# A change to a kernel

A Trainium2 kernel in raw Bass. Each change is traced through the code before it is run; then its result is given, and at the end why.

## The inputs

From the reference program:

~~~python
D_MODEL = 1024
BATCH = 1
SEQ = 256
DEPTH = 2
N_MIXERS = 2
N_A = (DEPTH + N_MIXERS - 1) // N_MIXERS
N_B = DEPTH // N_MIXERS
RWKV_HEAD = 64
RWKV_HEADS = D_MODEL // RWKV_HEAD
D_DECAY_LORA = max(32, int(round(1.8 * D_MODEL ** 0.5 / 32)) * 32)
D_AAA_LORA = max(32, int(round(1.8 * D_MODEL ** 0.5 / 32)) * 32)
D_MV_LORA = max(32, int(round(1.3 * D_MODEL ** 0.5 / 32)) * 32)
D_GATE_LORA = max(32, int(round(0.6 * D_MODEL ** 0.8 / 32)) * 32)
GN_EPS = RWKV_HEAD * 1e-5
ATT_HEADS = 16
ATT_HEAD_DIM = D_MODEL // ATT_HEADS
KV_LATENT = 128
IDX_HEADS = 8
IDX_DIM = 64
TOPK_MAX = 256
TOPK_DIV = 4
Q_BLOCK = 128
DSA_PROJ = ATT_HEADS * ATT_HEAD_DIM + KV_LATENT + IDX_HEADS * IDX_DIM + IDX_DIM + IDX_HEADS
REL_BUCKETS = 32
REL_MAX_DIST = 128
FFN_HIDDEN = -(-8 * D_MODEL // (3 * 256)) * 256
DEEPNORM_ALPHA = (2 * DEPTH) ** 0.25
DEEPNORM_BETA = (8 * DEPTH) ** -0.25
LN_EPS = 1e-5
DEPTH_2 = 4
N_MIXERS_2 = 3
N_FOX_LAYERS = (DEPTH_2 + 2) // 3
def setup_inputs(seed=0):
    out = dict(first_inputs(seed))
    for name, value in second_inputs(seed + 1).items():
        if name != "x":
            out[name + "_2"] = value
    return out
def setup_inputs(seed=0):
    import zlib
    import numpy as np
    out = dict(_drawn_inputs(seed))
    spreads = {}
    factors = {'rwkv_w1': 5.678,
     'rwkv_w2': 6.048,
     'rwkv_a1': 2.706,
     'rwkv_a2': 2.688,
     'rwkv_k_k': 5.525,
     'rwkv_k_a': 3.451,
     'rwkv_lnx_g': 4.338,
     'rwkv_lnx_b': 4.184,
     'dsa_kv_norm': 6.44,
     'fox_q_gain_2': 8.0,
     'fox_k_gain_2': 8.0,
     'gla_o_gain_2': 4.555,
     'gdn_o_gain_2': 5.702}
    for name, (base, spread) in spreads.items():
        noise = np.random.default_rng([zlib.crc32(name.encode()), seed]).standard_normal(out[name].shape)
        drawn = base * np.exp(spread * noise) if base else spread * noise
        out[name] = jnp.asarray(drawn.astype(out[name].dtype))
    for name, factor in factors.items():
        out[name] = (out[name] * factor).astype(out[name].dtype)
    return out
~~~

## The kernel

This version passes the check below. Parts that the changes do not touch are left out, as marked.

~~~python
from contextlib import ExitStack, contextmanager
import numpy as np
import concourse.bass as bass
from concourse import mybir
F32 = mybir.dt.float32
F32R = mybir.dt.float32r
U32 = mybir.dt.uint32
ALU = mybir.AluOpType
ACT = mybir.ActivationFunctionType
AX_X = mybir.AxisListType.X
P = 128
T = 256
NT = T // P
D = 1024
KD = D // P
COLS = 512
KG = 4
NRAW = 3
# ... lines 19 to 23 left out
RMS_EPS = 1e-6
# ... lines 25 to 58 left out
    where, at = {}, 0
# ... lines 60 to 64 left out
class Core:
    def __init__(self, nc, a, ctx):
        self.nc, self.a, self.ctx = nc, a, ctx
        self.names = 0
        _, self.where = constants()
# ... lines 70 to 72 left out
        self.at = base
        self.x = self.fixed("x_res", [P, NT, D])
        self.con = self.fixed("con", [P, ncon])
        self.cols = self.fixed("cols", [P, 384])
# ... lines 77 to 86 left out
        self.s1 = self.hth_at
        self.s2 = top
        self.ps = ctx.enter_context(nc.psum_tensor("ps", [P, 8, COLS], F32))
# ... lines 90 to 93 left out
        self.direct = ctx.enter_context(nc.semaphore("w_raw_used"))
        self.stored = ctx.enter_context(nc.semaphore("out_stored"))
        self.numbers, self.cleared = list(nc.free_semaphores), []
        self.chunks, self.jobs = [], {}
# ... lines 98 to 104 left out
    def place(self, name, shape, offset, dt=F32):
        n = int(np.prod(shape[1:])) * 4
        assert offset + n <= 229344, (name, offset, n)
        self.names += 1
        return self.nc.alloc_sbuf_tensor_at(f"{name}_{self.names}", shape, dt, offset=offset)
# ... lines 110 to 116 left out
    def c(self, name, rows=P):
        at, w = self.where[name]
        return self.con[0:rows, at:at + w]
    def plan(self, name, w, blocks, direct=False):
        ktot = w.shape[0] // P
        job = []
        for cols in blocks:
# ... lines 124 to 188 left out
        def sem(what):
            if what not in sems:
                sems[what] = nc.alloc_semaphore(f"{name}_{what}", num=self.numbers.pop(0))
            return sems[what]
# ... lines 193 to 199 left out
class Link:
    def __init__(self, eng, sem):
        self.eng, self.sem, self.n = eng, sem, 0
    def __call__(self, ins):
        self.n += 1
        ins.then_inc(self.sem, 1)
        self.eng.wait_ge(self.sem, self.n)
def bc_in(ap, n):
    return ap.unsqueeze(len(ap.shape)).broadcast_to([*ap.shape, n])
def bc_out(ap, n):
    return ap.unsqueeze(1).broadcast_to([ap.shape[0], n, *ap.shape[1:]])
MU, NORM_W, COND = 0, 48, 80
# ... lines 212 to 215 left out
    rows = core.place("rows", [P, 3, P], core.s0)
# ... lines 217 to 221 left out
                sp.dma_start(rows[at:at + src.shape[0], i, :], src).then_inc(sem("rows"), 16)
# ... lines 223 to 234 left out
        def _(pe):
            pe.wait_ge(sem("consts"), 16)
            pe.wait_ge(sem("rows"), 16 * 7)
            for i, n in enumerate((88, P, 96)):
                r = nc.tensor.transpose(core.ps[:, 0, i * P:i * P + n], rows[0:n, i, :], core.c("ident", n)[:, 0:n])
            r.then_inc(sem("turned"), 1)
        @block.scalar
        def _(act):
            act.wait_ge(sem("turned"), 1)
            for i, n in enumerate((88, P, 96)):
                nc.scalar.copy(core.cols[:, i * P:i * P + n], core.ps[:, 0, i * P:i * P + n]).then_inc(sem("cols"), 1)
            act.wait_ge(sem("cols"), 1)
            nc.scalar.activation(cs[:, :], core.cols[:, COND:COND + KD], ACT.Sigmoid).then_inc(sem("sig"), 1)
        @block.vector
        def _(dve):
            nc.vector.memset(core.condz[:, :, :], 0.0).then_inc(sem("zero"), 1)
            dve.wait_ge(sem("zero"), 1)
            dve.wait_ge(sem("sig"), 1)
            nc.vector.tensor_tensor(core.condz[:, :, 0], cs[:, :], core.cols[:, COND:COND + KD], ALU.mult).then_inc(sem("cond"), 1)
            dve.wait_ge(sem("cond"), 1)
class Ada:
    def __init__(self, core, at, items, banks):
        self.core, self.items, self.banks = core, items, banks
        self.part = [core.place("ada_part", [P, COLS], at + 2048 * i) for i in range(2)]
    def pe_sums(self, pe, sem, n):
        core, ps = self.core, self.core.ps
# ... lines 261 to 271 left out
        core, ps = self.core, self.core.ps
# ... lines 273 to 280 left out
        core = self.core
# ... lines 282 to 287 left out
        core = self.core
# ... lines 289 to 300 left out
        def _(sp):
            core.issue(sp, ada2[-1]["g"] + 1 + NRAW)
        @block.tensor
        def _(pe):
            for n in range(len(items)):
                ada.pe_sums(pe, sem, n)
                ada.pe_turn(pe, sem, n)
        @block.scalar
        def _(act):
            for n in range(len(items)):
                ada.act_part(act, sem, n)
        @block.vector
        def _(dve):
            for n in range(len(items)):
                ada.dve_cols(dve, sem, n)
def column(core, l, part):
    return core.modc[:, l, KD * part:KD * part + KD]
def stage_turn(core, name, src, scale, bias, full):
    nc, ps = core.nc, core.ps
    with core.stage(name) as (block, sem):
        @block.tensor
        def _(pe):
            for b in range(KD // 2):
                for j in range(2):
                    for t in range(NT):
                        k = 2 * b + j
                        r = nc.tensor.transpose(ps[:, b, j * T + t * P:j * T + t * P + P], src[:, t, k * P:k * P + P], core.c("ident"))
                r.then_inc(sem("pe"), 1)
        @block.scalar
        def _(act):
            for k in range(KD):
# ... lines 332 to 337 stand in the diff
        self.hi, self.lo = core.act_pair()
# ... lines 339 to 346 stand in the diff
            self.gs, self.bs, self.sc = st[:, 40:48], st[:, 48:56], st[:, 56:64]
    def sync(self, sp, sem):
        if self.kind == "ln":
            l, i = self.ln
            sp.dma_start(self.gb[:, 0, :], self.core.a["ln_g"][l, i:i + 1, :].broadcast_to([P, D])).then_inc(sem("gb"), 16)
            sp.dma_start(self.gb[:, 1, :], self.core.a["ln_b"][l, i:i + 1, :].broadcast_to([P, D])).then_inc(sem("gb"), 16)
    def pool(self, pool, sem):
        nc, core = self.core.nc, self.core
# ... lines 355 to 357 left out
        nc.gpsimd.tensor_tensor(self.rs, self.ve, core.c("mhalf")[:, 0:2], ALU.pow).then_inc(sem("rstd"), 1)
        if self.kind == "ln":
            pool.wait_ge(sem("xn"), NT)
            pool.wait_ge(sem("gb"), 32)
            for t in range(NT):
                nc.gpsimd.tensor_tensor(core.x[:, t, :], self.xn[:, t, :], self.gb[:, 0, :], ALU.mult).then_inc(sem("xg"), 1)
# ... lines 364 to 367 left out
        nc, core = self.core.nc, self.core
# ... lines 369 to 386 left out
            dve.wait_ge(sem("rstd"), 1)
# ... lines 388 to 393 left out
        nc, core = self.core.nc, self.core
# ... lines 395 to 398 left out
    def act_norm(self, act, sem):
        nc, core = self.core.nc, self.core
        if self.kind == "ln":
            act.wait_ge(sem("nm"), 1)
            act.wait_ge(sem("gs"), 3)
            for t in range(NT):
                nc.scalar.activation(self.xn[:, t, :], core.x[:, t, :], ACT.Identity, scale=self.rs[:, t:t + 1],
                                     bias=self.nm[:, t:t + 1]).then_inc(sem("xn"), 1)
        elif self.kind == "rms":
            act.wait_ge(sem("rstd"), 1)
            for t in range(NT):
                nc.scalar.activation(self.xn[:, t, :], core.x[:, t, :], ACT.Copy, scale=self.rs[:, t:t + 1]).then_inc(sem("xn"), 1)
    def pe(self, pe, sem):
        nc, core, ps = self.core.nc, self.core, self.core.ps
        frm = self.src if self.kind == "plain" else self.xn
        if self.kind != "plain":
            pe.wait_ge(sem("xn"), NT)
# ... lines 416 to 419 left out
                    r = nc.tensor.transpose(ps[:, 4 + b, j * T + t * P:j * T + t * P + P], frm[:, t, k * P:k * P + P], core.c("ident"))
            r.then_inc(sem("turn"), 1)
    def act_hi(self, act, sem, b):
        nc, ps = self.core.nc, self.core.ps
        act.wait_ge(sem("turn"), b + 1)
# ... lines 425 to 436 left out
        nc, ps = self.core.nc, self.core.ps
# ... lines 438 to 473 left out
def stage_project(core, name, src, evac, on, per_block=NT, side=None):
    nc = core.nc
    job = core.jobs[name]
    side = side or {}
    made = isinstance(src, Source)
    xh, xl = (src.hi, src.lo) if made else src
    chunks = [c for blk in job for c in blk]
    hi, lo = core.split_rings()
    ends = {blk[-1]["idx"]: n for n, blk in enumerate(job)}
    with core.stage(name) as (block, sem):
        def steady(eng, who, split, lead):
# ... lines 485 to 488 left out
            def take(n):
                if on == who:
                    eng.wait_ge(core.used, job[n][-1]["idx"] + 1)
                    evac(eng, n, lambda t: core.ps[:, 2 * (n % 2) + t, 0:job[n][0]["width"]], sem)
                if (who, n) in side:
                    side[who, n](eng, sem)
# ... lines 495 to 500 left out
                    due.append(ends[c["idx"]])
            for n in due:
                take(n)
        @block.sync
# ... lines 505 to 513 stand in the diff
                src.pe(pe, sem)
            for n, blk in enumerate(job):
                if n >= 2:
                    pe.wait_ge(sem("taken"), per_block * (n - 1))
                core.mm_block(pe, blk, hi, lo, xh, xl, lambda t: core.ps[:, 2 * (n % 2) + t, :],
                              src.ready(pe, sem) if made and n == 0 else None)
                if ("pe", n) in side:
                    side["pe", n](pe, sem)
        @block.scalar
        def _(act):
            steady(act, "act", lambda c: core.split_hi(act, hi, c),
                   (lambda split: src.act_lead(act, sem, split)) if made else None)
        @block.vector
        def _(dve):
            steady(dve, "dve", lambda c: core.split_lo(dve, hi, lo, c),
                   (lambda split: src.dve_lead(dve, sem, split)) if made else None)
        if made or ("pool", 0) in side:
            @block.gpsimd
            def _(pool):
                if made:
                    src.pool(pool, sem)
                if ("pool", 0) in side:
                    side["pool", 0](pool, sem)
def copy_out(core, dst):
    def evac(act, n, out, sem):
        for t in range(NT):
            core.nc.scalar.copy(dst(n, t), out(t)).then_inc(sem("taken"), 1)
    return evac
def residual_out(core, gated, at):
    nc = core.nc
    tmp = core.place("gy", [P, D // COLS, NT, COLS], at) if gated else None
    def evac(dve, n, out, sem):
        cols = slice(n * COLS, n * COLS + COLS)
        for t in range(NT):
            if not gated:
                nc.vector.tensor_tensor(core.x[:, t, cols], core.x[:, t, cols], out(t), ALU.add).then_inc(sem("taken"), 1)
            else:
                nc.vector.tensor_tensor(tmp[:, n, t, :], out(t), core.gates[:, cols], ALU.mult).then_inc(sem("taken"), 1)
        if gated:
            dve.wait_ge(sem("taken"), n * NT + NT)
# ... lines 554 to 556 left out
def stage_gate(core, l, part):
    nc, ps = core.nc, core.ps
    cols = column(core, l, part)
    with core.stage(f"gate{l}{part}") as (block, sem):
        @block.tensor
        def _(pe):
            for h in range(2):
                for j in range(4):
                    k = 4 * h + j
                    r = nc.tensor.matmul(ps[:, h, j * P:j * P + P], cols[:, k:k + 1].broadcast_to([P, P]), core.c("ident"), start=True, stop=True)
                r.then_inc(sem("mm"), 1)
        @block.scalar
        def _(act):
            for h in range(2):
                act.wait_ge(sem("mm"), h + 1)
                nc.scalar.copy(core.gates[:, h * COLS:h * COLS + COLS], ps[:, h, :]).then_inc(sem("gates"), 1)
def stage_ln(core, name, l, i):
    nc, a = core.nc, core.a
    gb = core.place("ln_gb", [P, 2, D], core.s0)
# ... lines 576 to 582 left out
        def _(sp):
            sp.dma_start(gb[:, 0, :], a["ln_g"][l, i:i + 1, :].broadcast_to([P, D])).then_inc(sem("gb"), 16)
            sp.dma_start(gb[:, 1, :], a["ln_b"][l, i:i + 1, :].broadcast_to([P, D])).then_inc(sem("gb"), 16)
        @block.gpsimd
        def _(pool):
            pool.wait_ge(sem("ve"), 2)
            nc.gpsimd.tensor_tensor(rs[:, :], ve[:, :], core.c("mhalf")[:, 0:2], ALU.pow).then_inc(sem("rstd"), 1)
# ... lines 590 to 599 left out
            dve.wait_ge(sem("rstd"), 1)
            dve.wait_ge(sem("gb"), 32)
# ... lines 602 to 608 left out
def stage_ffn_in(core, l, src, gh, gl, at):
    nc, ps = core.nc, core.ps
    job = core.jobs[f"ffn_in{l}"]
    chunks = [c for blk in job for c in blk]
# ... lines 613 to 616 left out
    with core.stage(f"ffn_in{l}") as (block, sem):
        @block.sync
        def _(sp):
            src.sync(sp, sem)
            core.issue(sp, chunks[-1]["g"] + 1 + NRAW)
        @block.gpsimd
        def _(pool):
            src.pool(pool, sem)
        def turn(pe, n):
# ... lines 626 to 692 left out
    at = core.s0 + 2 * 22528
    src = Source(core, "ln", at, ln=(l, 0), mod=(l, SH2, SC2))
# ... lines 695 to 699 left out
    core.at_end = True
    with core.stage("store") as (block, sem):
        @block.sync
        def _(sp):
            sp.dma_start(a["out"].rearrange("a (i p) d -> p (a i) d", p=P), core.x[:, :, :]).then_inc(core.stored, 16)
            sp.wait_ge(core.stored, 16)
# ... lines 706 to 718 left out
    nc, a, ps = core.nc, core.a, core.ps
    w1, a1, g1 = low_w
    job = [blk for n in "rkv" for blk in core.jobs[f"rwkv_{n}"]]
    chunks = [c for blk in job for c in blk]
# ... lines 723 to 726 left out
    part = [slice(q * KG, q * KG + KG) for q in range(2)]
# ... lines 728 to 742 left out
        def _(sp):
            core.issue(sp, NRAW)
            sp.dma_start(w1[:, :, :], a["rwkv_w1"][0].rearrange("(k p) n -> p k n", p=P)).then_inc(sem("low_w"), 16)
            sp.dma_start(a1[:, :, :], a["rwkv_a1"][0].rearrange("(k p) n -> p k n", p=P)).then_inc(sem("low_w"), 16)
            sp.dma_start(g1[:, :, :], a["rwkv_g1"][0].rearrange("(k p) n -> p k n", p=P)).then_inc(sem("low_w"), 16)
            core.issue(sp, chunks[-1]["g"] + 1 + NRAW)
            sp.wait_ge(sem("low_w"), 48)
        @block.tensor
        def _(pe):
            for n, blk in enumerate(job):
                if n >= 2:
                    pe.wait_ge(sem("taken"), NT * (n - 1))
                ready = (lambda k: pe.wait_ge(sem("xlo"), n // 2 * 2 + k // KG)) if n % 2 == 0 else None
                core.mm_block(pe, blk, hi, lo, xh, xl, lambda t: ps[:, 2 * (n % 2) + t, :], ready)
# ... lines 757 to 767 left out
                    nc.scalar.copy(dst, ps[:, 2 * (n % 2) + t, :]).then_inc(sem("taken"), 1)
# ... lines 769 to 787 left out
    nc, a, ps = core.nc, core.a, core.ps
    w1, a1, g1 = low_w
    kk, rows, st = w["kk"], w["rows"], w["st"]
    flat = lambda x: x[:, :, :].rearrange("p i d -> p (i d)")
    by_head = lambda x: x[:, :, :].rearrange("p i (h j) -> p (i h) j", j=64)
# ... lines 793 to 807 left out
                sp.dma_start(rows[:, i, :], a[n].broadcast_to([P, D])).then_inc(sem("rows"), 16)
# ... lines 809 to 817 left out
            nc.vector.memset(low[64:65, 0:2, 0, :], 1.0).then_inc(sem("ones"), 1)
# ... lines 819 to 827 left out
            dve.wait_ge(sem("rn"), 1)
# ... lines 829 to 840 left out
            pe.wait_ge(sem("ones"), 1)
# ... lines 842 to 874 left out
            pool.wait_ge(sem("rows"), 48)
            nc.gpsimd.tensor_tensor(kk[:, :, :], m.k[:, :, :], bc_out(rows[:, 0, :], NT), ALU.mult).then_inc(sem("kk"), 1)
            pool.wait_ge(sem("n2"), 3)
            nc.gpsimd.tensor_tensor(st[:, 32:64], st[:, 32:64], core.c("mhalf")[:, 0:32], ALU.pow).then_inc(sem("rn"), 1)
# ... lines 879 to 881 left out
    nc, a, ps = core.nc, core.a, core.ps
    kk, ep, en, ex, rows, st = w["kk"], w["ep"], w["en"], w["ex"], w["rows"], w["st"]
    R, K, A = m.r, m.k, m.a
    flat = lambda x: x[:, :, :].rearrange("p i d -> p (i d)")
    by_head = lambda x: x[:, :, :].rearrange("p i (h j) -> p (i h) j", j=64)
# ... lines 887 to 913 left out
        def _(pool):
            pool.wait_ge(sem("dve"), 1)
            nc.gpsimd.tensor_tensor(A[:, :, :], A[:, :, :], kk[:, :, :], ALU.mult).then_inc(sem("kka"), 1)
# ... lines 917 to 933 left out
    def __init__(self, core, at, upper=False):
        self.core, self.ps, self.upper = core, core.ps, upper
# ... lines 936 to 943 left out
    def pe(self, pe, sem, rnd, a_t, pause=None):
# ... lines 945 to 966 left out
    def act(self, act, sem, rnd, pause=None):
# ... lines 968 to 977 left out
    def dve(self, dve, sem, rnd, a_all, pause=None):
        nc, core = self.core.nc, self.core
# ... lines 980 to 983 left out
                nc.vector.tensor_copy(b[:, :, :], bc_out(core.c("ident"), 4)).then_inc(sem(f"inv_ok{g}"), 1)
# ... lines 985 to 1000 left out
def stage_rwkv_tile(core, m, w, t, items):
    nc, ps = core.nc, core.ps
    art, bt, kt, gram, rhs, sa, state = w["art"], w["bt"], w["kt"], w["gram"], w["rhs"], w["sa"], w["state"]
    inv = w["inv"]
    Y = w["y"]
# ... lines 1006 to 1008 left out
    with core.stage(f"rwkv_tile{t}") as (block, sem):
        @block.sync
        def _(sp):
            last = max([c["g"] for l, b in items for c in core.jobs[f"ada{l}"][b]], default=-1)
            core.issue(sp, last + 1 + NRAW)
        heads = [[8 * r + h for h in range(8)] for r in range(2)]
        def rows(h):
            return slice(64 * (h % 2), 64 * (h % 2) + 64)
        @block.tensor
        def _(pe):
            for k in range(KD):
                if k >= 2:
                    pe.wait_ge(sem("turn_out"), k - 1)
                for i, src in enumerate((w["kk"], m.r, m.a, m.k)):
                    r = nc.tensor.transpose(ps[:, k % 2, i * P:i * P + P], src[:, t, k * P:k * P + P], core.c("ident"))
# ... lines 1024 to 1043 stand in the diff
                        (ada.pe_sums, ada.pe_turn)[half](pe, sem, slot(r_, n))
                inv.pe(pe, sem, r_, lambda g, i: gram[:, 4 * g + i, 0:P], pause)
                if items:
                    pe.wait_ge(sem("ada_cols"), min(share * (r_ + 1), len(items)))
                for g in range(2):
                    pe.wait_ge(sem(f"inv_ok{g}"), 2 * (r_ + 1) * (inv.LEVELS + 1))
# ... lines 1050 to 1055 left out
                pe.wait_ge(sem("rhs"), r_ + 1)
# ... lines 1057 to 1060 left out
                pe.wait_ge(sem("sa"), r_ + 1)
                for j, h in enumerate(heads[r_]):
# ... lines 1063 to 1066 left out
                    r = nc.tensor.matmul(out, gram[:, j, P:2 * P], sa[:, 64 * j:64 * j + 64], start=False, stop=not t or j % 2 == 1)
                r.then_inc(sem("y_mm"), 1)
                if t == 0:
                    for q in range(4):
                        p = 4 * r_ + q
                        ch = slice(P * p, P * p + P)
# ... lines 1073 to 1078 stand in the diff
                act.wait_ge(sem("turn"), k + 1)
                nc.scalar.copy(art[:, k, :, :].rearrange("p a t -> p (a t)"), ps[:, k % 2, 0:T]).then_inc(sem("turn_a"), 1)
            for r_ in range(2):
                inv.act(act, sem, r_, lambda n: ada.act_part(act, sem, slot(r_, n)) if slot(r_, n) is not None else None)
                act.wait_ge(sem("rhs_mm"), r_ + 1)
                nc.scalar.copy(rhs[:, :], ps[:, 0, :]).then_inc(sem("rhs"), 1)
                act.wait_ge(sem("sa_mm"), r_ + 1)
                nc.scalar.copy(sa[:, :], ps[:, 1, :]).then_inc(sem("sa"), 1)
                act.wait_ge(sem("y_mm"), r_ + 1)
                nc.scalar.copy(Y[:, t, r_ * COLS:r_ * COLS + COLS], ps[:, 0, :]).then_inc(sem("y_out"), 1)
        @block.vector
        def _(dve):
            for k in range(KD):
# ... lines 1092 to 1110 stand in the diff
                    dve.wait_ge(sem("state_mm"), r_ + 1)
                    for half in range(2):
                        ch = slice(64 * half, 64 * half + 64)
                        nc.vector.tensor_tensor(state[ch, 4 * r_:4 * r_ + 4, 64 * half:64 * half + 64],
                                                ps[ch, 1, :].rearrange("p (q i) -> p q i", i=P)[:, :, 64 * half:64 * half + 64],
                                                bc_in(w["across"][ch, 4 * r_:4 * r_ + 4], 64), ALU.mult).then_inc(sem("state"), 1)
def stage_rwkv_finish(core, m, w):
    nc, a = core.nc, core.a
    Y, st, rows, O = w["y"], w["st"], w["rows"], m.r
    flat = lambda x: x[:, :, :].rearrange("p i d -> p (i d)")
    by_head = lambda x: x[:, :, :].rearrange("p i (h j) -> p (i h) j", j=64)
    scr = w["scr"]
    with core.stage("rwkv_finish") as (block, sem):
        @block.sync
        def _(sp):
            for i, n in enumerate(("rwkv_lnx_g", "rwkv_lnx_b")):
                sp.dma_start(rows[:, i, :], a[n].broadcast_to([P, D])).then_inc(sem("rows"), 16)
        @block.gpsimd
        def _(pool):
            nc.gpsimd.tensor_tensor(by_head(m.v), by_head(m.v), bc_in(w["bonus"][:, :], 64), ALU.mult).then_inc(sem("bonus"), 1)
            pool.wait_ge(sem("var"), 1)
            nc.gpsimd.tensor_tensor(st[:, 32:64], st[:, 32:64], core.c("mhalf")[:, 0:32], ALU.pow).then_inc(sem("rstd"), 1)
# ... lines 1133 to 1141 left out
            dve.wait_ge(sem("rstd"), 1)
            link(nc.vector.tensor_tensor(by_head(Y), by_head(Y), bc_in(st[:, 32:64], 64), ALU.mult))
            dve.wait_ge(sem("rows"), 32)
# ... lines 1145 to 1149 left out
def rwkv(core, later):
# ... lines 1151 to 1162 left out
    def put(name, shape):
        nonlocal at
        w[name] = core.place(name, shape, at)
        at += -(-int(np.prod(shape[1:])) * 4 // 32) * 32
# ... lines 1167 to 1173 left out
    at = m.free
    part = at
# ... lines 1176 to 1178 left out
    at = part
# ... lines 1180 to 1204 left out
    nc, a, ps = core.nc, core.a, core.ps
    proj, st, ckv, kdup = w["proj"], w["st"], w["ckv"], w["kdup"]
# ... lines 1207 to 1268 left out
        def _(pool):
            pool.wait_ge(sem("ms"), 1)
            nc.gpsimd.tensor_tensor(st[:, 4:6], st[:, 2:4], core.c("mhalf")[:, 0:2], ALU.pow).then_inc(sem("rstd"), 1)
# ... lines 1272 to 1339 left out
def stage_dsa_attend(core, w):
# ... lines 1341 to 1343 left out
    with core.stage("dsa_attend") as (block, sem):
# ... lines 1345 to 1417 left out
        def _(act):
            def exps(n):
# ... lines 1420 to 1422 left out
                for j in range(4):
                    nc.scalar.activation(lg[:, n % 2, j, 0:nk], lg[:, n % 2, j, 0:nk], ACT.Exp,
                                         bias=mx[:, 32 + 4 * n + j:33 + 4 * n + j],
# ... lines 1426 to 1432 left out
def dsa(core):
    at = core.s0
    w = {}
    def put(name, shape):
        nonlocal at
        w[name] = core.place(name, shape, at)
        at += -(-int(np.prod(shape[1:])) * 4 // 32) * 32
# ... lines 1440 to 1450 left out
    part = at
# ... lines 1452 to 1456 left out
    at = part
    for name, shape in (("lg", [P, 2, 4, T]), ("bm", [P, 2, 4, T]), ("mx", [P, 64]), ("sm", [P, 64]), ("pt", [P, NT, 4, P]),
                        ("ol", [P, 4, P])):
        put(name, shape)
    stage_dsa_attend(core, w)
    stage_gate(core, 1, GT1)
# ... lines 1463 to 1533 stand in the diff
    units = [(t, g) for t in range(NT) for g in range(2)]
    lf = w["lf"]
    with core.stage(f"fox{i}_attend") as (block, sem):
        def logits(pe, n):
# ... lines 1538 to 1575 left out
        def _(dve):
            nc.vector.tensor_copy(w["ntri"][:, 0:P], core.c("neg_tri")).then_inc(sem("ntri"), 1)
            nc.vector.memset(w["ntri"][:, P:T], -1.0).then_inc(sem("ntri"), 1)
            def top(n):
# ... lines 1580 to 1584 left out
                for j in range(4):
                    nc.vector.tensor_tensor_reduce(out=lg[:, n % 2, j, 0:nk],
                                                   in0=ps[:, 2 * (n % 2) + j // 2, (j % 2) * T:(j % 2) * T + nk],
                                                   in1=core.c(f"causal{t}")[:, 0:nk], scale=1.0, scalar=-3.0e38,
                                                   op0=ALU.add, op1=ALU.max, accum_out=mx[:, 4 * n + j:4 * n + j + 1]).then_inc(sem("max"), 1)
# ... lines 1590 to 1592 left out
            for n, (t, g) in enumerate(units):
                if n + 1 < len(units):
                    top(n + 1)
                dve.wait_ge(sem("turn"), n + 1)
# ... lines 1597 to 1601 left out
                dve.wait_ge(sem("o_mm"), n + 1)
                dve.wait_ge(sem("rsum"), n + 1)
                cols = slice(g * COLS, g * COLS + COLS)
                nc.vector.tensor_tensor(o[:, t, cols].rearrange("p (h d) -> p h d", d=P),
# ... lines 1606 to 1614 stand in the diff
                for j in range(4):
                    nc.scalar.activation(lg[:, n % 2, j, 0:nk], lg[:, n % 2, j, 0:nk], ACT.Exp,
                                         bias=mx[:, 16 + 4 * n + j:17 + 4 * n + j],
                                         accum_out=sm[:, 4 * n + j:4 * n + j + 1]).then_inc(sem("exp"), 1)
def fox(core, layer, i):
    at = core.s0
    w = {}
    def put(name, shape):
        nonlocal at
        w[name] = core.place(name, shape, at)
        at += -(-int(np.prod(shape[1:])) * 4 // 32) * 32
    for n in "qkvz":
        put(n, [P, NT, D])
    put("f", [P, NT, FH])
    w["o"] = w["q"]
    def dst(b, t):
# ... lines 1631 to 1645 stand in the diff
    stage_project(core, f"fox_out{i}", Source(core, "plain", None, src=w["o"]), residual_out(core, False, None), "dve")
LH = 4
LV = 256
GLA_N = 3 * D + 16
def stage_gla_prepare(core, w, i):
    nc, a, ps = core.nc, core.a, core.ps
    q, k, z, gl, la, tmp = w["q"], w["k"], w["z"], w["gl"], w["la"], w["tmp"]
    ep, en, qt, kt, glt, up = w["ep"], w["en"], w["qt"], w["kt"], w["glt"], w["up"]
    with core.stage(f"gla{i}_prepare") as (block, sem):
        @block.sync
        def _(sp):
            sp.dma_start(up[0:16, :], a["gla_w_gate_up_2"][i]).then_inc(sem("up"), 16)
            sp.dma_start(up[16:17, :], a["gla_b_gate_2"][i:i + 1, :]).then_inc(sem("up"), 16)
# ... lines 1659 to 1717 left out
def stage_gla_tiles(core, w, i):
    nc, ps = core.nc, core.ps
    qt, kt, at_, v, o, state, st = w["qt"], w["kt"], w["at"], w["v"], w["o"], w["state"], w["st"]
    rows = w["rows"]
    with core.stage(f"gla{i}_tiles") as (block, sem):
        @block.sync
        def _(sp):
            sp.dma_start(rows[:, :], core.a["gla_o_gain_2"][i:i + 1, :].broadcast_to([P, LV])).then_inc(sem("gain"), 16)
# ... lines 1726 to 1756 left out
        def _(pool):
            pool.wait_ge(sem("ms"), 1)
            nc.gpsimd.tensor_tensor(st[:, 8:16], st[:, 8:16], core.c("mhalf")[:, 0:8], ALU.pow).then_inc(sem("rstd"), 1)
# ... lines 1760 to 1784 left out
    def put(name, shape):
        nonlocal at
        w[name] = core.place(name, shape, at)
        at += -(-int(np.prod(shape[1:])) * 4 // 32) * 32
# ... lines 1789 to 1794 left out
    def dst(b, t):
        if b < 2:
            return w["qk"[b]][:, t, :]
        if b < 6:
            return w["vz"[b // 2 - 1]][:, t, b % 2 * COLS:b % 2 * COLS + COLS]
        return w["gl"][:, t, 0:16]
# ... lines 1801 to 1810 left out
QH = 4
# ... lines 1812 to 1870 left out
        def _(sp):
            sp.dma_start(vec[:, 0, :], a["gdn_a_log_2"][i:i + 1, :].broadcast_to([P, VH])).then_inc(sem("vec"), 16)
            sp.dma_start(vec[:, 1, :], a["gdn_dt_bias_2"][i:i + 1, :].broadcast_to([P, VH])).then_inc(sem("vec"), 16)
# ... lines 1874 to 1943 left out
def stage_gdn_tile(core, w, i, t):
# ... lines 1945 to 1948 left out
    with core.stage(f"gdn{i}_tile{t}") as (block, sem):
# ... lines 1950 to 2010 left out
        def _(pool):
            pool.wait_ge(sem("dec"), 2)
            nc.gpsimd.tensor_tensor(dec[:, :, :], dec[:, :, :], bc_in(w["nbeta"][:, t, :], P), ALU.mult).then_inc(sem("decb"), 1)
        @block.vector
        def _(dve):
            for c in range(4):
                dve.wait_ge(sem("diff"), c + 1)
                dst, mask = (dec, "strict") if c < 2 else (dect, "incl_t")
# ... lines 2019 to 2050 left out
def stage_gdn_finish(core, w, i):
    nc, a = core.nc, core.a
    o, st, rows = w["o"], w["st"], w["rows"]
    by_head = lambda x: x[:, :, :].rearrange("p i (h j) -> p (i h) j", j=P)
    with core.stage(f"gdn{i}_finish") as (block, sem):
        @block.sync
        def _(sp):
            sp.dma_start(rows[:, :], a["gdn_o_gain_2"][i:i + 1, :].broadcast_to([P, P])).then_inc(sem("gain"), 16)
        @block.scalar
        def _(act):
            nc.scalar.activation(w["sq"][:, :, :], o[:, :, :], ACT.Square).then_inc(sem("sq"), 1)
        @block.gpsimd
        def _(pool):
            pool.wait_ge(sem("ms"), 1)
            nc.gpsimd.tensor_tensor(st[:, 16:32], st[:, 16:32], core.c("mhalf")[:, 0:16], ALU.pow).then_inc(sem("rstd"), 1)
# ... lines 2066 to 2076 left out
def gdn(core, layer, i):
    at = core.s0
    w = {}
    def put(name, shape):
        nonlocal at
        w[name] = core.place(name, shape, at)
        at += -(-int(np.prod(shape[1:])) * 4 // 32) * 32
# ... lines 2084 to 2087 left out
    def dst(b, t):
        if b < 4:
            return w["u"][:, t, b * COLS:b * COLS + COLS]
        if b < 6:
            return w["z"][:, t, (b - 4) * COLS:(b - 3) * COLS]
        return w["ab"][:, t, :]
# ... lines 2094 to 2099 left out
    part = at
# ... lines 2101 to 2111 left out
    assert at + 12288 <= core.s2
    for t in range(NT):
        stage_gdn_tile(core, w, i, t)
    stage_gdn_finish(core, w, i)
# ... lines 2116 to 2121 stand in the diff
def plan_weights(core, first, later):
    a = core.a
    plan_mod(core, first)
    ffn_cols = [[(c, T), (F + c, T)] for c in range(0, F, T)]
    on = core.on
    for l in range(2):
# ... lines 2128 to 2132 left out
        elif on(f"mix{l}"):
            core.plan("dsa_in", a["dsa_w_in"][0], blocks(DSA_N))
            core.plan("dsa_out", a["dsa_w_out"][0], blocks(D))
        if on(f"ffn{l}"):
            core.plan(f"ffn_in{l}", a["ffn_w_in"][l], ffn_cols)
            core.plan(f"ffn_out{l}", a["ffn_w_out"][l], blocks(D))
    for layer in range(4):
# ... lines 2140 to 2146 stand in the diff
        core = Core(nc, a, ctx)
        core.on = lambda what: only is None or what in only.split("+")
        mod = [(l, n) for l in range(2) for n in range(6 * D // COLS)]
        wanted = [(l, n) for l, n in mod if core.on(f"mix{l}") or core.on(f"ffn{l}")]
        if core.on("mix0"):
            first, later = mod[0:2 * D // COLS], mod[2 * D // COLS:]
# ... lines 2153 to 2194 left out
~~~

## The check

Each version is built for the chip and then run in the instruction-level simulator with its race detector on. The run must end, and the outputs must be finite and agree with the reference within bounds. A version can fail by a data race, a semaphore race, a deadlock, NaN or inf, wrong values, a read of memory that it has not written, or a refusal by the build. The simulator fills memory that was never written with NaN and refuses most reads of bytes that still belong to an earlier tile.

## Change 1, to the kernel above

~~~diff
--- before.py
+++ after.py
@@ -332,6 +332,7 @@
                 act.wait_ge(sem("pe"), k // 2 + 1)
                 nc.scalar.activation(full[:, k, :], ps[:, k // 2, (k % 2) * T:(k % 2) * T + T], ACT.Identity,
                                      scale=scale[:, k:k + 1], bias=bias[:, k:k + 1]).then_inc(sem("turned"), 1)
+SOURCE_BYTES = 16384 + 256
 class Source:
     def __init__(self, core, kind, at, src=None, scale=None, ln=None, mod=None):
         self.core, self.kind, self.src, self.scale, self.ln, self.mod = core, kind, src, scale, ln, mod
@@ -339,8 +340,9 @@
         if kind != "plain":
             self.xn = core.place("xn", [P, NT, D], at)
             self.full = core.place("xfull", [P, KD, T], at + 8192)
-            self.gb = core.place("ln_gb", [P, 2, D], at + 16384)
-            st = core.place("nstat", [P, 64], at + 24576)
+            st = core.place("nstat", [P, 64], at + 16384)
+            if kind == "ln":
+                self.gb = core.place("ln_gb", [P, 2, D], at + 16384 + 256)
             self.bn = st[:, 0:24].rearrange("p (t h s) -> p t h s", t=NT, h=2)
             self.mv = st[:, 24:28].rearrange("p (t s) -> p t s", t=NT)
             self.ve, self.rs, self.nm, self.ss = st[:, 28:30], st[:, 30:32], st[:, 32:34], st[:, 34:36]
@@ -505,9 +507,9 @@
         def _(sp):
             if made:
                 src.sync(sp, sem)
-            core.issue(sp, chunks[-1]["g"] + 1 + NRAW)
             if ("sync", 0) in side:
                 side["sync", 0](sp, sem)
+            core.issue(sp, chunks[-1]["g"] + 1 + NRAW)
         @block.tensor
         def _(pe):
             if made:
@@ -1024,20 +1026,21 @@
                 r.then_inc(sem("turn"), 1)
             for r_ in range(2):
                 for j, h in enumerate(heads[r_]):
-                    n = 8 * r_ + j
                     p = h // 2
-                    if n == 0:
-                        pe.wait_ge(sem("turn_out"), KD)
-                    if n >= 2:
-                        pe.wait_ge(sem("gram"), n - 1)
-                    if r_ == 1 and j < 2:
+                    if r_ == 0 and j % 2 == 0:
+                        pe.wait_ge(sem("turn_out"), KD if j < 2 else p + 1)
+                    if r_ == 1 and j == 0:
                         pe.wait_ge(sem("y_out"), 1)
                         pe.wait_ge(sem("sa"), 1)
                         if t == 0:
                             pe.wait_ge(sem("state"), 2)
-                    ar = art[rows(h), p, :, :].rearrange("p a t -> p (a t)")
-                    nc.tensor.matmul(ps[:, n % 2, 0:T], bt[rows(h), p, :], ar, start=True, stop=True)
-                    nc.tensor.matmul(ps[:, n % 2, T:2 * T], kt[rows(h), p, :], ar, start=True, stop=True).then_inc(sem("grams"), 1)
+                    if j % 2:
+                        for i, b in enumerate((bt, kt)):
+                            for x in range(2):
+                                ar = art[rows(x), p, :, :].rearrange("p a t -> p (a t)")
+                                r = nc.tensor.matmul(ps[:, j - 1 + x, i * T:i * T + T], b[rows(x), p, :], ar, start=True, stop=True)
+                                if i:
+                                    r.then_inc(sem("grams"), 1)
                 pe.wait_ge(sem("gram"), 8 * r_ + 8)
                 def pause(n, half):
                     if slot(r_, n) is not None:
@@ -1073,6 +1076,11 @@
                         nc.tensor.matmul(ps[:, 1, q * P:q * P + P], m.k[:, 0, ch], m.v[:, 0, ch], start=True, stop=False)
                         r = nc.tensor.matmul(ps[:, 1, q * P:q * P + P], m.a[:, 0, ch], sa[:, q * P:q * P + P], start=False, stop=True)
                     r.then_inc(sem("state_mm"), 1)
+        if t == 0:
+            @block.gpsimd
+            def _(pool):
+                nc.gpsimd.memset(gram[:, :, :], 0.0).then_inc(sem("zero"), 1)
+                nc.gpsimd.memset(state[:, :, :], 0.0).then_inc(sem("zero"), 1)
         @block.scalar
         def _(act):
             for k in range(KD):
@@ -1092,19 +1100,15 @@
                 dve.wait_ge(sem("turn_a"), k + 1)
                 nc.vector.tensor_copy(bt[:, k, :], ps[:, k % 2, T:T + P]).then_inc(sem("bt"), 1)
                 nc.vector.tensor_copy(kt[:, k, :], ps[:, k % 2, T + P:T + 2 * P]).then_inc(sem("turn_out"), 1)
-            for j in range(8):
-                nc.vector.memset(gram[:, j, :], 0.0).then_inc(sem("zero"), 1)
             if t == 0:
-                nc.vector.memset(state[:, :, :], 0.0).then_inc(sem("zero_s"), 1)
-                dve.wait_ge(sem("zero_s"), 1)
-            dve.wait_ge(sem("zero"), 8)
+                dve.wait_ge(sem("zero"), 2)
             for r_ in range(2):
                 for j in range(8):
                     n = 8 * r_ + j
                     dve.wait_ge(sem("grams"), n + 1)
                     if r_ == 1 and j == 0:
                         dve.wait_ge(sem("y_mm"), 1)
-                    nc.vector.copy_predicated(gram[:, j, :], core.c("gram_mask").bitcast(U32), ps[:, n % 2, :]).then_inc(sem("gram"), 1)
+                    nc.vector.copy_predicated(gram[:, j, :], core.c("gram_mask").bitcast(U32), ps[:, j, :]).then_inc(sem("gram"), 1)
                 inv.dve(dve, sem, r_, lambda g: gram[:, 4 * g:4 * g + 4, 0:P],
                         pause=lambda n: ada.dve_cols(dve, sem, slot(r_, n)) if slot(r_, n) is not None else None)
                 if t == 0:
@@ -1463,71 +1467,106 @@
     stage_project(core, "dsa_out", Source(core, "plain", None, src=w["o"]), residual_out(core, True, core.s0), "dve")
 FH = 8
 FOX_N = 4 * D + FH
-def stage_fox_prepare(core, w, i):
+def fox_sides(core, w, i):
     nc, a, ps = core.nc, core.a, core.ps
-    q, k, z, st = w["q"], w["k"], w["z"], w["st"]
+    st, sq, gains, fb, lf, tmp = w["st"], w["sq"], w["gains"], w["fb"], w["lf"], w["tmp"]
     by_head = lambda x: x[:, :, :].rearrange("p i (h j) -> p (i h) j", j=P)
     flat = lambda x: x[:, :, :].rearrange("p i d -> p (i d)")
-    gains, fb, lf, tmp = w["gains"], w["fb"], w["lf"], w["tmp"]
-    with core.stage(f"fox{i}_prepare") as (block, sem):
-        @block.sync
-        def _(sp):
-            sp.dma_start(w["grow"][0:1, :], a["fox_q_gain_2"][i:i + 1, :]).then_inc(sem("gain"), 16)
-            sp.dma_start(w["grow"][1:2, :], a["fox_k_gain_2"][i:i + 1, :]).then_inc(sem("gain"), 16)
-            sp.dma_start(fb[:, :], a["fox_b_f_2"][i:i + 1, :].broadcast_to([P, FH])).then_inc(sem("fb"), 16)
-        @block.scalar
-        def _(act):
-            nc.scalar.activation(w["sq"][:, 0:2, :].rearrange("p i d -> p (i d)"), flat(q), ACT.Square).then_inc(sem("sq"), 1)
-            nc.scalar.activation(w["sq"][:, 2:4, :].rearrange("p i d -> p (i d)"), flat(k), ACT.Square).then_inc(sem("sq"), 1)
-            act.wait_ge(sem("f_abs"), 1)
-            nc.scalar.activation(tmp[:, 1, :], tmp[:, 1, :], ACT.Exp, scale=-1.0).then_inc(sem("fe"), 1)
-            act.wait_ge(sem("fe"), 1)
-            nc.scalar.activation(tmp[:, 1, :], tmp[:, 1, :], ACT.Ln, bias=core.c("ones")[:, 0:1]).then_inc(sem("fe"), 1)
-            nc.scalar.activation(flat(z), flat(z), ACT.Silu).then_inc(sem("z"), 1)
-            act.wait_ge(sem("gt"), 1)
-            nc.scalar.activation(gains[:, 0:1], ps[:, 7, 0:1], ACT.Copy, scale=float(P ** -0.5)).then_inc(sem("gains"), 1)
-            nc.scalar.copy(gains[:, 1:2], ps[:, 7, 1:2]).then_inc(sem("gains"), 1)
-            act.wait_ge(sem("gains"), 2)
-            for b in range(2 * KD):
-                act.wait_ge(sem("turn"), b + 1)
-                src, j = b // KD, b % KD
-                nc.scalar.activation((w["qt"], w["kt"])[src][:, j, :], ps[:, b % 4, 0:T], ACT.Copy,
-                                     scale=gains[:, src:src + 1]).then_inc(sem("turned"), 1)
-        @block.gpsimd
-        def _(pool):
-            pool.wait_ge(sem("ms"), 2)
-            nc.gpsimd.tensor_tensor(st[:, 32:64], st[:, 32:64], core.c("mhalf")[:, 0:32], ALU.pow).then_inc(sem("rstd"), 1)
-        @block.vector
-        def _(dve):
-            link = Link(dve, sem("dve"))
-            dve.wait_ge(sem("fb"), 16)
-            link(nc.vector.tensor_tensor(lf[:, :, :], w["f"][:, :, :], bc_out(fb[:, :], NT), ALU.add))
-            fl = lf[:, :, :].rearrange("p i h -> p (i h)")
-            link(nc.vector.tensor_scalar(tmp[:, 0, :], fl, -1.0, None, ALU.mult))
-            nc.vector.tensor_tensor(tmp[:, 1, :], tmp[:, 0, :], fl, ALU.max).then_inc(sem("f_abs"), 1)
-            dve.wait_ge(sem("f_abs"), 1)
-            link(nc.vector.tensor_scalar(tmp[:, 0, :], fl, 0.0, None, ALU.min))
-            for s in range(2):
-                dve.wait_ge(sem("sq"), s + 1)
-                link(nc.vector.reduce_sum(st[:, 16 * s:16 * s + 16],
-                                          w["sq"][:, 2 * s:2 * s + 2, :].rearrange("p i (h j) -> p (i h) j", j=P), axis=AX_X))
-            nc.vector.tensor_scalar(st[:, 32:64], st[:, 0:32], 1.0 / P, RMS_EPS, ALU.mult, ALU.add).then_inc(sem("ms"), 2)
-            dve.wait_ge(sem("fe"), 2)
-            nc.vector.tensor_tensor(fl, tmp[:, 0, :], tmp[:, 1, :], ALU.subtract).then_inc(sem("lf"), 1)
-            dve.wait_ge(sem("rstd"), 1)
-            for s, x in enumerate((q, k)):
-                nc.vector.tensor_tensor(by_head(x), by_head(x), bc_in(st[:, 32 + 16 * s:48 + 16 * s], P), ALU.mult).then_inc(sem("norm"), 1)
-        @block.tensor
-        def _(pe):
-            pe.wait_ge(sem("gain"), 32)
-            nc.tensor.transpose(ps[:, 7, 0:2], w["grow"][0:2, :], core.c("ident", 2)[:, 0:2]).then_inc(sem("gt"), 1)
-            for b in range(2 * KD):
-                pe.wait_ge(sem("norm"), b // KD + 1)
-                if b >= 4:
-                    pe.wait_ge(sem("turned"), b - 3)
-                for t in range(NT):
-                    r = nc.tensor.transpose(ps[:, b % 4, t * P:t * P + P], (q, k)[b // KD][:, t, (b % KD) * P:(b % KD) * P + P], core.c("ident"))
-                r.then_inc(sem("turn"), 1)
+    fl = flat(lf)
+    qk = (w["q"], w["k"])
+    side = {}
+    def on(eng, n):
+        def add(fn):
+            side[eng, n] = fn
+        return add
+    @on("sync", 0)
+    def _(sp, sem):
+        sp.dma_start(w["grow"][0:1, :], a["fox_q_gain_2"][i:i + 1, :]).then_inc(sem("gain"), 16)
+        sp.dma_start(w["grow"][1:2, :], a["fox_k_gain_2"][i:i + 1, :]).then_inc(sem("gain"), 16)
+        sp.dma_start(fb[:, :], a["fox_b_f_2"][i:i + 1, :].broadcast_to([P, FH])).then_inc(sem("fb"), 16)
+    @on("dve", 1)
+    def _(dve, sem):
+        dve.wait_ge(sem("fb"), 16)
+        dve.wait_ge(sem("taken"), NT)
+        nc.vector.tensor_tensor(lf[:, :, :], w["f"][:, :, :], bc_out(fb[:, :], NT), ALU.add).then_inc(sem("f"), 1)
+        dve.wait_ge(sem("f"), 1)
+        nc.vector.tensor_scalar(tmp[:, 0, :], fl, -1.0, None, ALU.mult).then_inc(sem("f"), 1)
+        dve.wait_ge(sem("f"), 2)
+        nc.vector.tensor_tensor(tmp[:, 1, :], tmp[:, 0, :], fl, ALU.max).then_inc(sem("f_abs"), 1)
+        dve.wait_ge(sem("f_abs"), 1)
+        nc.vector.tensor_scalar(tmp[:, 0, :], fl, 0.0, None, ALU.min).then_inc(sem("f"), 1)
+    @on("act", 1)
+    def _(act, sem):
+        act.wait_ge(sem("f_abs"), 1)
+        nc.scalar.activation(tmp[:, 1, :], tmp[:, 1, :], ACT.Exp, scale=-1.0).then_inc(sem("fe"), 1)
+        act.wait_ge(sem("fe"), 1)
+        nc.scalar.activation(tmp[:, 1, :], tmp[:, 1, :], ACT.Ln, bias=core.c("ones")[:, 0:1]).then_inc(sem("fe"), 1)
+    @on("dve", 2)
+    def _(dve, sem):
+        dve.wait_ge(sem("fe"), 2)
+        dve.wait_ge(sem("f"), 3)
+        nc.vector.tensor_tensor(fl, tmp[:, 0, :], tmp[:, 1, :], ALU.subtract).then_inc(sem("lf"), 1)
+    @on("pe", 1)
+    def _(pe, sem):
+        pe.wait_ge(sem("gain"), 32)
+        nc.tensor.transpose(ps[:, 7, 0:2], w["grow"][0:2, :], core.c("ident", 2)[:, 0:2]).then_inc(sem("gt"), 1)
+    def squares(s):
+        def fn(act, sem):
+            act.wait_ge(sem("taken"), NT * (2 * s + 3))
+            if s == 0:
+                act.wait_ge(sem("gt"), 1)
+                nc.scalar.activation(gains[:, 0:1], ps[:, 7, 0:1], ACT.Copy, scale=float(P ** -0.5)).then_inc(sem("gains"), 1)
+                nc.scalar.copy(gains[:, 1:2], ps[:, 7, 1:2]).then_inc(sem("gains"), 1)
+            else:
+                act.wait_ge(sem("ms"), 1)
+            nc.scalar.activation(flat(sq), flat(qk[s]), ACT.Square).then_inc(sem("sq"), 1)
+        return fn
+    def sums(s):
+        def fn(dve, sem):
+            dve.wait_ge(sem("sq"), s + 1)
+            nc.vector.reduce_sum(st[:, 16 * s:16 * s + 16], by_head(sq), axis=AX_X).then_inc(sem("sums"), 1)
+            dve.wait_ge(sem("sums"), s + 1)
+            nc.vector.tensor_scalar(st[:, 32 + 16 * s:48 + 16 * s], st[:, 16 * s:16 * s + 16], 1.0 / P, RMS_EPS, ALU.mult, ALU.add).then_inc(sem("ms"), 1)
+        return fn
+    @on("pool", 0)
+    def _(pool, sem):
+        for s in range(2):
+            pool.wait_ge(sem("ms"), s + 1)
+            nc.gpsimd.tensor_tensor(st[:, 32 + 16 * s:48 + 16 * s], st[:, 32 + 16 * s:48 + 16 * s], core.c("mhalf")[:, 0:16], ALU.pow).then_inc(sem("rn"), 1)
+    def norm(s):
+        def fn(dve, sem):
+            dve.wait_ge(sem("rn"), s + 1)
+            nc.vector.tensor_tensor(by_head(qk[s]), by_head(qk[s]), bc_in(st[:, 32 + 16 * s:48 + 16 * s], P), ALU.mult).then_inc(sem("norm"), 1)
+        return fn
+    def turn(s):
+        def fn(pe, sem):
+            pe.wait_ge(sem("norm"), s + 1)
+            pe.wait_ge(sem("gains"), 2)
+            if s:
+                pe.wait_ge(sem("qk_out"), KD // 2)
+            for b in range(KD // 2):
+                for j in range(2):
+                    for t in range(NT):
+                        k = 2 * b + j
+                        r = nc.tensor.transpose(ps[:, 4 + b, j * T + t * P:j * T + t * P + P], qk[s][:, t, k * P:k * P + P], core.c("ident"))
+                r.then_inc(sem("qk_turn"), 1)
+        return fn
+    def turned(s):
+        def fn(act, sem):
+            if s == 0:
+                act.wait_ge(sem("gains"), 2)
+            for b in range(KD // 2):
+                act.wait_ge(sem("qk_turn"), s * KD // 2 + b + 1)
+                nc.scalar.activation((w["qt"], w["kt"])[s][:, 2 * b:2 * b + 2, :], ps[:, 4 + b, :].rearrange("p (k t) -> p k t", t=T), ACT.Copy,
+                                     scale=gains[:, s:s + 1]).then_inc(sem("qk_out"), 1)
+        return fn
+    for s in range(2):
+        side["act", 2 + 2 * s] = squares(s)
+        side["dve", 3 + 2 * s] = sums(s)
+        side["dve", 4 + 2 * s] = norm(s)
+        side["pe", 5 + 2 * s] = turn(s)
+        side["act", 5 + 2 * s] = turned(s)
+    return side
 def stage_fox_attend(core, w, i):
     nc, ps = core.nc, core.ps
     lg, mx, sm, pt, o = w["lg"], w["mx"], w["sm"], w["pt"], w["o"]
@@ -1606,9 +1645,11 @@
                                         ps[:, 6 + n % 2, :].rearrange("p (h d) -> p h d", d=P),
                                         bc_in(sm[:, 16 + 4 * n:20 + 4 * n], P), ALU.mult).then_inc(sem("o"), 1)
                 dve.wait_ge(sem("o"), n + 1)
+                dve.wait_ge(sem("z"), 1)
                 nc.vector.tensor_tensor(o[:, t, cols], o[:, t, cols], w["z"][:, t, cols], ALU.mult).then_inc(sem("oz"), 1)
         @block.scalar
         def _(act):
+            nc.scalar.activation(w["z"][:, :, :], w["z"][:, :, :], ACT.Silu).then_inc(sem("z"), 1)
             for n, (t, g) in enumerate(units):
                 nk = P * (t + 1)
                 act.wait_ge(sem("nmax"), n + 1)
@@ -1631,15 +1672,17 @@
         if b == 8:
             return w["f"][:, t, :]
         return w["qkvz"[b // 2]][:, t, b % 2 * COLS:b % 2 * COLS + COLS]
-    src = Source(core, "rms", at, scale=core.cols[:, NORM_W + layer * KD:NORM_W + layer * KD + KD])
-    stage_project(core, f"fox_in{i}", src, copy_out(core, dst), "act")
+    def dst(b, t):
+        if b == 0:
+            return w["f"][:, t, :]
+        return w["qkvz"[(b - 1) // 2]][:, t, (b - 1) % 2 * COLS:(b - 1) % 2 * COLS + COLS]
     for name, shape in (("st", [P, 64]), ("gains", [P, 2]), ("fb", [P, FH]), ("lf", [P, NT, FH]), ("tmp", [P, 2, NT * FH]),
                         ("grow", [2, P]), ("ntri", [P, T]), ("qt", [P, KD, T]), ("kt", [P, KD, T])):
         put(name, shape)
-    part = at
-    put("sq", [P, 4, D])
-    stage_fox_prepare(core, w, i)
-    at = part
+    src = Source(core, "rms", at, scale=core.cols[:, NORM_W + layer * KD:NORM_W + layer * KD + KD])
+    w["sq"] = src.xn
+    assert at + SOURCE_BYTES <= core.s1
+    stage_project(core, f"fox_in{i}", src, copy_out(core, dst), "act", side=fox_sides(core, w, i))
     for name, shape in (("lg", [P, 2, 4, T]), ("mx", [P, 32]), ("sm", [P, 32]), ("pt", [P, NT, 4, P])):
         put(name, shape)
     stage_fox_attend(core, w, i)
@@ -2116,6 +2159,9 @@
     stage_project(core, f"gdn_out{i}", Source(core, "plain", None, src=w["o"]), residual_out(core, False, None), "dve")
 def blocks(n, at=0):
     return [(at + c, min(COLS, n - c)) for c in range(0, n, COLS)]
+def in_blocks(kind, n):
+    b = blocks(n)
+    return b[-1:] + b[:-1] if kind == "fox" else b
 def plan_mod(core, items):
     for l, b in items:
         core.plan(f"ada{l}", core.a["ada_w"][l], [(b * COLS, COLS)], direct=True)
@@ -2140,7 +2186,7 @@
         if on(f"sec{layer}"):
             kind, i = ("fox", "gla", "gdn")[layer % 3], layer // 3
             n = {"fox": FOX_N, "gla": GLA_N, "gdn": GDN_N}[kind]
-            core.plan(f"{kind}_in{i}", a[f"{kind}_w_in_2"][i], blocks(n))
+            core.plan(f"{kind}_in{i}", a[f"{kind}_w_in_2"][i], in_blocks(kind, n))
             core.plan(f"{kind}_out{i}", a[f"{kind}_w_out_2"][i], blocks(D))
 def program(nc, a, only=None):
     with ExitStack() as ctx:
~~~

### Trace

1. The hunks in order.
   - `Source`: `st` moves to `at + 16384`; `gb` moves to `at + 16640` and exists only for kind "ln". `SOURCE_BYTES` is 16640.
   - `stage_project` sync: the side call now precedes `core.issue`.
   - `stage_rwkv_tile` PE: gram matmuls are paired by heads and go to banks `j-1+x` (0 to 7) instead of `n % 2`. The waits on "turn_out", "gram", "y_out", "sa" and "state" change.
   - Same stage: a gpsimd block at t == 0 zeroes `gram` and `state`; the DVE memsets go, and the copy reads `ps[:, j, :]`.
   - fox: `stage_fox_prepare` becomes side functions of `fox_in`; Silu moves into attend; block order changes through `in_blocks`; `sq` aliases `src.xn`; buffers are placed before the source.

2. Source layout. `xn` takes 8192 bytes at `at`, `xfull` 8 * 256 * 4 = 8192 at `at + 8192`, `st` 256 bytes at 16384, `gb` 8192 at 16640. The old end was 24576 + 256 = 24832, and the new end is 16640 + 8192 = 24832. These ranges are disjoint. `self.gb` is used only under kind "ln" in the printed `sync` and `pool`.

3. Sync order. The three fox DMAs go before the weight issue. They write `grow` and `fb`, placed in this layer's work area. The previous stage has ended before them. Weight issue only starts later, and nothing in these DMAs waits. Other users of ("sync", 0) are not printed.

4. Gram banks, r_ = 0. The transposes use banks 0 and 1 for k 0 to 7. At j = 0 the wait is on "turn_out" >= 8, but matmuls are issued only at odd j. j = 1 writes banks 0 and 1, with p = 0. "turn_out" is incremented by DVE once per k after `kt`, so 8 means both `bt` and `kt` are out. Does it cover `art`? DVE waits "turn_a" >= k + 1 before its copy, so ACT's copies are finished. The later waits, p + 1 = 2, 3, 4, are already met.

5. Are banks 2 to 7 free at r_ = 0? The stage boundary has passed, and PE in this stage used only 0 and 1. Each matmul writes `ps[:, j-1+x, i*T:i*T+T]`. Rows 0-63 and 64-127 are different row tiles. For i = 0: x = 0 writes bank j-1, x = 1 writes bank j. For i = 1 the same. Consecutive matmuls are in different banks, but x = 1, i = 0 (bank j) is followed by x = 0, i = 1 (bank j-1), whose earlier write there came from the same row tile. Each bank therefore sees one row tile only, which meets the PSUM page's rule in the Trainium skill that different row tiles must not be in one bank together.

6. Start flags. `start=True` on i = 1 clears the bank's bits while columns 0:256 hold finished data. The PSUM page of the Trainium skill says only bits are cleared, not data, so the finished half stays.

7. Semaphore "grams". It is incremented for i = 1 only, x = 0 then x = 1, so two per pair, 8 per round. DVE waits n + 1 and reads bank j. For n = 0, "grams" = 1 is the i = 1 matmul into bank 0; the i = 0 one into that bank was earlier in PE order, and matmuls complete in order. For n = 1 the bank is 1. At n = 7 the value is 8 and the bank 7.

8. Can DVE reading bank 0 meet PE writing it? Pair j = 3 writes banks 2 and 3, never the ones in use. After the pairs PE waits "gram" >= 8, so `inv.pe` starts with all banks drained, whatever banks it uses.

9. Round 1. At j = 0 PE waits "y_out" >= 1 and "sa" >= 1, and for t == 0 "state" >= 2. Bank 0 held rhs then y, read by ACT before "y_out" 1. Bank 1 held sa then the state product; for t == 0 DVE reads it under "state" 1 and 2. Banks 2 to 7 held the inverse rounds. Are they drained? PE had waited "inv_ok{g}" >= 2 * (LEVELS + 1), the last updates by DVE, and "ada_cols" >= share for the ada banks. Earlier inverse reads by ACT precede later products that DVE consumes. The inverse body is left out; its final evacuation is covered by the printed waits.

10. Overwriting `gram` in round 1. DVE waits "y_mm" >= 1 before j = 0, and PE read `gram` for y of round 0 before that increment. At r_ = 1 the wait "gram" >= 8 * 1 + 8 = 16 matches 16 increments.

11. Zeroing only at t == 0. Does `gram` at t = 1 still hold zeros where the mask is zero? `copy_predicated` writes only masked places, and the mask is the same each time, so unmasked places keep the zero unless another writer exists. `inv.pe` and the matmuls only read `gram`; the a_all argument is read by `inv.dve`. Is `gram` aliased with something written between the tiles? Placement lines 1167 to 1204 are left out; the two tile stages use the same `w`, and the printed code between them writes none of it. Previously round 1 already reused round 0's zeros.

12. Gpsimd memsets: "zero" reaches 2 only when both have completed. Both increments are on one queue, and a wait for 2 needs both. `gram` is [P, 8, 512] and `state` a work tensor, both SBUF, legal for gpsimd. Does PE read `state` before DVE passes the wait? PE needs "gram" 8, which follows. Could the memset run against a previous reader? It is inside the stage. Does ACT or PE at t == 0 use an alias of `gram` in this stage? The old DVE memset ran after the transposes; now it runs at once. If `gram` shared bytes with `kk`, which the transposes read, that would matter; `kk`, `m.r`, `m.a` and `m.k` are read here and `m.k`, `m.a` again later for the state. An alias with `kk` is the only possible one and the placement is not printed, so no fault can be shown there.

13. fox block order. FOX_N = 4104, blocks gives 9; the last, width 8, moves first. `dst(0)` = `f`, b = 1, 2 are q, 3, 4 k, 5, 6 v, 7, 8 z. The old `dst` is shadowed by the new one. "taken" gains 2 per block; q is complete at 2 * 3 = 6 and k at 2 * 5 = 10. `squares(0)` waits NT * 3 = 6 at act slot 2, and `take` evacuates before the side, so block 2 is issued by then. `squares(1)` waits 10 at slot 4. Both match.

14. Is `xn` free for `sq`? PE transposes `xn` before any product, and block 2 evacuated implies those transposes completed. `sq` shape [P, NT, D] equals `xn`. `squares(1)` waits "ms" >= 1, after sums(0) read `sq`.

15. Semaphore names against `Source`: it uses "rstd", "xn", "turn", "gb", "ve" and, unprinted for kind rms, perhaps "sq", "ms" or "ss". The new names include "sq", "sums", "ms", "rn", "norm", "f", "gains", "qk_turn", "qk_out", so the reused "rstd" and "turn" of the source were avoided. Lines 369 to 398 are left out, so the rest cannot be tested; the visible renames are consistent.

16. PSUM in the project stage. Products use banks 0 to 3; the source turns through `ps[:, 4 + b]`, banks 4 to 7. The gain transpose writes bank 7 at pe slot 1, after block 1's products. Have the source turns been evacuated from bank 7? Block 0 needs all `hi`/`lo` of x, so yes. `gains` is written by ACT at slot 2 after "gt"; `turn(0)` waits "gains" >= 2 before overwriting bank 7.

17. Deadlock order. PE slot 5 `turn(0)` waits "norm" 1, DVE slot 4, which needs "rn" 1, from "ms" 1 at DVE slot 3, from "sq" 1 at ACT slot 2, from taken 6. The DVE and ACT slots are reached while splitting chunks for later blocks. PE at slot 5 has already done blocks up to 5, whose chunks are split after at most take 4 or so by each engine. `turned(0)` at ACT slot 5 needs "qk_turn", from PE after block 5, and take 5 needs block 5 used: consistent. `turn(1)` at slot 7 needs "norm" 2 from DVE slot 6, "sq" 2 from ACT slot 4, and "qk_out" 4 from ACT slot 5. ACT slot 5 precedes take 6, and PE block 7 needs "taken" 12, from ACT take 5; all earlier. DVE reaches its takes by its own split position. ACT slot 1 waits "f_abs" from DVE slot 1, and DVE slot 2 waits "fe" from ACT slot 1. DVE slot 1 waits "taken" >= 2, ACT take 0. No cycle appears.

18. `turned` writes [P, 2, T] from a bank viewed (k t), scale `gains`, so columns match j * T + t * P. `turn(1)` waits "qk_out" >= 4, draining banks 4 to 7. Pool pow in place on `st` 32:48 then 48:64 follows its "ms"; `norm` reads after "rn". DVE writes 48:64 while Pool or DVE uses 32:48, disjoint. `fox_sides` uses `w["st"]`, separate from the source's `nstat`.

19. Space. Before the source: five tensors q, k, v, z 32768, `f`, then `qt`, `kt` 16384, and small ones, near 51.5 KiB; the assert guards `at + 16640 <= core.s1`. The base is not printed. Afterwards `lg` overwrites `xn` in the next stage, 16384 bytes, smaller than before with `sq`.

20. Silu in attend: ACT runs it first on `z` as [P, NT, D], all elements; DVE waits "z" >= 1 before multiplying. `dve` "o" waits remain. The final `f` chain ends in "lf" within the earlier stage, whose boundary orders attend's reads.

21. The riskiest access is `gram` at t = 1, which relies on zeros from t = 0; the constant mask and read-only uses close it. Next is the bank 7 gain transpose, closed by "gains" >= 2. Nothing printed leads to a failure, so a pass is forecast, with remaining doubt in the unprinted placement and source semaphores.

Verdict before the run: it passes the check (chance of passing: 70 in 100).

### Result

The version passed the check.

## Why change 1 passed

A near version deadlocked:

~~~text
DeadlockException: Deadlock detected!
simulate(): machine quiescent with 12 timeline(s) still parked — deadlock:
  Core 0: DVE waits for SP, SP waits for DVE.
  Core 0: DVE is stuck at I-9033 (EventSemaphore, just before kernel.py:1491): fox_in0_fb (Sem176) is 0 and must be >= 16. SP I-8349 (DMACopy, kernel.py:1486) would add 16, but comes 26 instructions after I-8312, where SP is stuck.
  Core 0: SP is stuck at I-8312 (EventSemaphore, just before kernel.py:150): w_lo_done (Sem104) is 102 and must be >= 103. DVE I-9043 (TensorTensor, kernel.py:165) would add 1, but comes 6 instructions after I-9033, where DVE is stuck; 73 more instructions would add to it.
[cut]
~~~

From that version to this one:

~~~diff
--- before.py
+++ after.py
@@ -508,7 +508,7 @@
             if made:
                 src.sync(sp, sem)
-            core.issue(sp, chunks[-1]["g"] + 1 + NRAW)
             if ("sync", 0) in side:
                 side["sync", 0](sp, sem)
+            core.issue(sp, chunks[-1]["g"] + 1 + NRAW)
         @block.tensor
         def _(pe):
~~~

The place that could most easily have broken is the sync block of `stage_project`. There SP runs the fox side DMAs and the weight stream of `core.issue`. The first DVE side of `fox_sides`, `("dve", 1)`, begins with `dve.wait_ge(sem("fb"), 16)`, and DVE also does the low splits that let SP issue more weights.

What keeps it right is the order in that block: `side["sync", 0](sp, sem)` now stands before `core.issue(sp, chunks[-1]["g"] + 1 + NRAW)`. The side waits on nothing, so the "fb" DMA is issued before SP can stall in the weight stream.

The near version has `core.issue` first. Its message shows the cycle that results: SP is parked at I-8312 because `w_lo_done` is 102 and must be 103. DVE I-9043 would add 1, but DVE is parked at I-9033, where `fox_in0_fb` is 0 and must be 16. SP I-8349, the DMA that adds 16, comes 26 instructions after I-8312. Each queue holds the instruction that the other awaits behind its own wait.

The rule comes from the message and the code: an in-order queue must not put a DMA behind a wait that the DMA's consumer meets only after its own wait for that DMA.

On a chip. No chip run of this version is shown, and a pass in the simulator leaves that open.

The trace in hindsight. The forecast was right. No step closed the real risk. Step 3 saw that "nothing in these DMAs waits" but not why their place matters. Step 17's "No cycle appears" holds for this version, yet it names only "taken" for DVE slot 1 and omits the "fb" wait.

Step 19 is false twice. "near 51.5 KiB": the buffers before the source total 51264 bytes, about 50.1 KiB. "`lg` overwrites `xn` in the next stage, 16384 bytes": `lg` and `xn` are 8192 bytes each; 16384 was the old `sq`.

Step 12's "An alias with `kk` is the only possible one" is a guess about unprinted placement; steps 9, 11, 15 and 16 also rest partly on left-out lines. The pass settles for the simulator the doubts over `gram` placement, semaphore names, bank 7 and the `core.s1` assert.

To carry over. When work with its own DMAs is merged into a stage whose sync queue also streams weights, check that each such DMA is issued before any wait of the stream that the engine consuming that DMA meets only after its own wait for that DMA.
